# A change to a kernel

A Trainium2 kernel in raw Bass. Each change is traced through the code before it is run; then its result is given, and at the end why.

## The inputs

From the reference program:

~~~python
D_MODEL = 1024
BATCH = 1
SEQ = 512
DEPTH = 1
DEC_BATCH = 1
DEC_SEQ = 2048
PAST_LEN = 128
N_MEM = 256
BRANCH_W = 512
N_BRANCH = 3
EPS = 1e-6
GLA_HEADS = 4
GLA_DK = 64
GLA_DV = 128
GLA_RANK = 16
GLA_TAU = 16.0
GLA_CHUNK = 64
GLA_Q = GLA_HEADS * GLA_DK
GLA_V = GLA_HEADS * GLA_DV
DIFF_HEADS = 4
DIFF_HD = 64
DIFF_DV = 2 * DIFF_HD
DIFF_QK = DIFF_HEADS * 2 * DIFF_HD
DIFF_V = DIFF_HEADS * DIFF_DV
Q_BLOCK = 128
CROSS_HEADS = 4
CROSS_HD = 128
CROSS_Q = CROSS_HEADS * CROSS_HD
SPLITS = (GLA_Q, GLA_Q, GLA_V, 2 * GLA_RANK, BRANCH_W,
          DIFF_QK, DIFF_QK, DIFF_V, BRANCH_W,
          CROSS_Q, BRANCH_W, N_BRANCH * D_MODEL)
IN_COLS = GLA_Q * 2 + GLA_V + 2 * GLA_RANK + BRANCH_W + DIFF_QK * 2 + DIFF_V + BRANCH_W + CROSS_Q + BRANCH_W + N_BRANCH * D_MODEL
kernel_name = "hybrid_gla_diffattn_memxattn_encoder"
_drawn_inputs = setup_inputs
def setup_inputs(seed: int = 0) -> dict:
    key = jax.random.key(seed)
    ks = jax.random.split(key, 17)
    f32 = jnp.float32
    nrm = lambda k, s: jax.random.normal(k, s, f32)
    return {
        "x_prompt": nrm(ks[0], (BATCH, SEQ, D_MODEL)),
        "x_sample": nrm(ks[1], (DEC_BATCH, DEC_SEQ, D_MODEL)),
        "mem_prompt": nrm(ks[2], (BATCH, N_MEM, D_MODEL)),
        "mem_sample": nrm(ks[3], (DEC_BATCH, N_MEM, D_MODEL)),
        "norm_g": 1.0 + 0.02 * nrm(ks[4], (DEPTH, D_MODEL)),
        "w_in": nrm(ks[5], (DEPTH, D_MODEL, IN_COLS)) * D_MODEL ** -0.5,
        "gla_gate_w2": nrm(ks[6], (DEPTH, 2, GLA_RANK, GLA_Q)) * GLA_RANK ** -0.5,
        "gla_gate_b": 0.1 * nrm(ks[7], (DEPTH, 2, GLA_Q)),
        "gla_norm_g": 1.0 + 0.02 * nrm(ks[8], (DEPTH, GLA_DV)),
        "diff_lambda": 0.1 * nrm(ks[9], (DEPTH, 4, DIFF_HD)),
        "diff_norm_g": 1.0 + 0.02 * nrm(ks[10], (DEPTH, DIFF_DV)),
        "mem_norm_g": 1.0 + 0.02 * nrm(ks[11], (DEPTH, D_MODEL)),
        "w_mem_kv": nrm(ks[12], (DEPTH, D_MODEL, 2 * CROSS_Q)) * D_MODEL ** -0.5,
        "w_branch": nrm(ks[13], (DEPTH, N_BRANCH, BRANCH_W, D_MODEL)) * BRANCH_W ** -0.5,
        "w_out": nrm(ks[14], (DEPTH, D_MODEL, D_MODEL)) * D_MODEL ** -0.5,
        "final_norm_g": 1.0 + 0.02 * nrm(ks[15], (D_MODEL,)),
    }
def setup_inputs(seed=0):
    import zlib
    import numpy as np
    out = dict(_drawn_inputs(seed))
    spreads = {}
    factors = {'norm_g': 3.57,
     'gla_gate_b': 4.502,
     'gla_norm_g': 8.0,
     'diff_lambda': 8.0,
     'diff_norm_g': 8.0,
     'mem_norm_g': 8.0,
     'final_norm_g': 2.859}
    for name, (base, spread) in spreads.items():
        noise = np.random.default_rng([zlib.crc32(name.encode()), seed]).standard_normal(out[name].shape)
        drawn = base * np.exp(spread * noise) if base else spread * noise
        out[name] = __import__('jax').numpy.asarray(drawn.astype(out[name].dtype))
    for name, factor in factors.items():
        out[name] = (out[name] * factor).astype(out[name].dtype)
    return out
~~~

## The kernel

This version passes the check below. Parts that the changes do not touch are left out, as marked.

~~~python
import concourse.bass as bass
from concourse import mybir
from contextlib import ExitStack
import numpy as np
FP32 = mybir.dt.float32
FP32R = mybir.dt.float32r
I32 = mybir.dt.int32
ALU = mybir.AluOpType
ACT = mybir.ActivationFunctionType
AXX = mybir.AxisListType.X
P = 128
D = 1024
KT = D // P
SEQS = (512, 2048)
TOK = sum(SEQS)
# ... lines 16 to 18 left out
CH = 512
EPS = 1e-6
LAMBDA_INIT = 0.2
H = 4
GK = 64
GV = 128
RANK = 16
TAU = 16.0
W = 512
N_FEAT = 16
# ... lines 29 to 32 left out
LEVELS = (64, 32, 16, 8, 4, 2, 1)
class Mem:
    def __init__(self, nc, ctx, phase):
        self.nc, self.ctx, self.phase = nc, ctx, phase
        self.allocated = []
    def sb(self, name, shape, dtype=FP32):
        return self.ctx.enter_context(self.nc.sbuf_tensor(f"{self.phase}_{name}", shape, dtype))
    def ps(self, name, shape):
        return self.ctx.enter_context(self.nc.psum_tensor(f"{self.phase}_{name}", shape, FP32))
    def sem(self, name):
        s = self.nc.alloc_semaphore(f"{self.phase}_{name}")
        self.allocated.append(s)
        return s
# ... lines 46 to 51 left out
    def sems(self, name, n):
        return [self.sem(f"{name}{i}") for i in range(n)]
# ... lines 54 to 57 left out
class Chain:
    def __init__(self, engine, semaphore, base=0):
        self.engine, self.semaphore, self.base, self.n = engine, semaphore, base, 0
# ... lines 61 to 68 left out
    for _ in range(3):
# ... lines 70 to 76 left out
def phase_norm(nc, x_all, gains, ident_dram, hT_hi, hT_lo):
    with ExitStack() as ctx:
        m = Mem(nc, ctx, "norm")
        B = 2
# ... lines 81 to 84 left out
        ident = m.sb("ident", [P, P])
# ... lines 86 to 99 left out
        block = m.block()
# ... lines 101 to 104 left out
        def _(sp):
            sp.dma_start(gain[:, :, :], gains).then_inc(consts_in, 16)
            sp.dma_start(ident[:, :], ident_dram).then_inc(consts_in, 16)
            with sp.Fori(0, n) as i:
                for b in range(B):
                    sp.wait_ge(normed, i * B)
                    sp.dma_start(x[:, b, :], rows(x_all, i * (B * P) + b * P, P)).then_inc(x_in[b], 16)
# ... lines 112 to 131 left out
        def _(dve):
            dve.wait_ge(consts_in, 32)
            for g, (i0, i1) in enumerate(((0, n_x), (n_x, n))):
                with dve.Fori(i0, i1) as i:
                    for b in range(B):
# ... lines 137 to 145 left out
                        for j in range(2):
                            half = slice(4 * j, 4 * j + 4)
# ... lines 148 to 151 left out
        def _(pe):
            pe.wait_ge(consts_in, 32)
            with pe.Fori(0, n) as i:
                for b in range(B):
                    pe.wait_ge(normed, i * B + (b + 1))
                    pe.wait_ge(lo_ready, i * B)
                    for k in range(KT):
                        done = pe.transpose(tp[:, b, k // 4, (k % 4) * P:(k % 4 + 1) * P], xn[:, b, k * P:(k + 1) * P], ident[:, :])
                    done.then_inc(transposed, 1)
def phase_project(nc, name, hT_hi, hT_lo, first_token, n_chunks, w_stream, n_stream, w_narrow, w_values, featT, narrowT, values):
    with ExitStack() as ctx:
        m = Mem(nc, ctx, name)
        NV, NN = len(w_values), len(w_narrow)
        SLOTS, BANKS, TT, COLS = 2, 4, CH // P, W // P
# ... lines 166 to 181 left out
        stored = m.sems("stored", SLOTS)
        block = m.block()
        def resident_piece(u):
# ... lines 185 to 187 left out
            cols = slice(c * P, (c + 1) * P)
# ... lines 189 to 195 left out
        def _(sp):
# ... lines 197 to 200 left out
            with sp.Fori(0, n_chunks) as c:
                sp.wait_ge(unit_done, c * per)
                for k in range(KT):
                    cols = bass.ds(c * CH + first_token, CH)
# ... lines 205 to 223 left out
        def _(pool):
            for u in range(n_split):
                _, hi, lo = resident_piece(u)
                pool.wait_ge(hi_split, u + 1)
                pool.tensor_tensor(lo, raw[:, u % SLOTS], hi, ALU.subtract).then_inc(lo_split, 1)
            with pool.Fori(0, n_chunks) as c:
                with pool.Fori(0, n_stream // SLOTS) as i:
                    for s in range(SLOTS):
                        pool.wait_ge(hi_split, c * n_stream + i * SLOTS + (n_split + s + 1))
                        pool.tensor_tensor(w_lo[:, s], raw[:, raw_slot[s]], w_hi[:, s], ALU.subtract).then_inc(lo_split, 1)
        @block.tensor
        def _(pe):
            with pe.Fori(0, n_chunks) as c:
                for u in range(n_resident):
# ... lines 238 to 242 left out
                    for k in range(KT):
# ... lines 244 to 247 left out
                        else:
                            v, t = divmod(u - NN, TT)
                            tok = slice(t * P, (t + 1) * P)
# ... lines 251 to 263 left out
        def _(act):
            act.preload_act_table(ACT.Exp)
            with act.Fori(0, n_chunks) as c:
                for u in range(n_resident):
# ... lines 268 to 277 left out
                    act.dma_start(dst, out[:, s]).then_inc(stored[s], 16)
                with act.Fori(0, n_stream // BANKS) as i:
                    for b in range(BANKS):
# ... lines 281 to 283 left out
                        act.wait_ge(stored[s], c * (16 * out_per[s]) + i * (16 * BANKS // SLOTS) + 16 * (out_before[s] + b // SLOTS))
                        act.activation(out[:, s], acc[:, (n_resident + b) % BANKS], ACT.Copy).then_inc(evacuated, 1)
                        act.wait_ge(evacuated, unit)
                        dst = featT[bass.ds(i * BANKS + b, 1), :, bass.ds(c * CH, CH)].rearrange("o p t -> p (o t)")
                        act.dma_start(dst, out[:, s]).then_inc(stored[s], 16)
            for s in range(SLOTS):
                act.wait_ge(stored[s], n_chunks * 16 * out_per[s])
def phase_decay(nc, narrowT, w2, L_hi, L_lo):
    with ExitStack() as ctx:
        m = Mem(nc, ctx, "decay")
        B, N2 = 4, 2 * H * GK
        K = 2 * RANK + 1
# ... lines 296 to 302 left out
        glr_in = m.sems("glr_in", B)
# ... lines 304 to 308 left out
        stored = m.sems("stored", B)
        block = m.block()
        n = TOK // P // B
        @block.sync
        def _(sp):
            sp.dma_start(weights[:, :], w2).then_inc(weights_in, 16)
            with sp.Fori(0, n) as i:
                for b in range(B):
                    sp.wait_ge(logits_ready, i * B)
                    sp.dma_start(glr[0:K - 1, b], narrowT[0:K - 1, bass.ds(i * (B * P) + b * P, P)]).then_inc(glr_in[b], 16)
                for b in range(B):
                    dst = bass.ds(i * (B * P) + b * P, P)
                    sp.wait_ge(lo_ready, i * B + (b + 1))
                    sp.dma_start(L_hi[dst, :], hi[:, b].bitcast(FP32)).then_inc(stored[b], 16)
                    sp.dma_start(L_lo[dst, :], lo[:, b].bitcast(FP32)).then_inc(stored[b], 16)
            for b in range(B):
                sp.wait_ge(stored[b], n * 32)
        @block.tensor
        def _(pe):
            pe.wait_ge(weights_in, 16)
            pe.wait_ge(ones_ready, 1)
            with pe.Fori(0, n) as i:
                for b in range(B):
                    pe.wait_ge(glr_in[b], i * 16 + 16)
                    pe.wait_ge(L_ready, i * B)
                    pe.matmul(logits[:, b], glr[:, b], weights[:, :], start=True, stop=True).then_inc(logits_ready, 1)
        @block.scalar
        def _(act):
            act.preload_act_table_set("natural_log_exp_and_others")
            with act.Fori(0, n) as i:
                for b in range(B):
                    step = Chain(act, act_steps, i * (3 * B) + 3 * b)
                    act.wait_ge(logits_ready, i * B + (b + 1))
                    step(act.activation(mag[:, b], logits[:, b], ACT.Abs))
                    step(act.activation(expo[:, b], mag[:, b], ACT.Exp, scale=-1.0))
                    act.wait_ge(L_ready, i * B)
                    step(act.activation(log[:, b], expo[:, b], ACT.Ln, bias=1.0))
        @block.vector
        def _(dve):
            dve.memset(glr[K - 1:K, :, :], 1.0).then_inc(ones_ready, 1)
            with dve.Fori(0, n) as i:
                for b in range(B):
                    dve.wait_ge(act_steps, i * (3 * B) + (3 * b + 3))
                    dve.wait_ge(stored[b], i * 32)
                    dve.scalar_tensor_tensor(L[:, b], logits[:, b], 0.0, log[:, b], ALU.min, ALU.subtract).then_inc(L_ready, 1)
                    dve.wait_ge(L_ready, i * B + (b + 1))
                    dve.tensor_copy(hi[:, b], L[:, b]).then_inc(hi_ready, 1)
                    dve.wait_ge(hi_ready, i * B + (b + 1))
                    dve.tensor_tensor(lo[:, b], L[:, b], hi[:, b], ALU.subtract).then_inc(lo_ready, 1)
N_TYPES = len(LEVELS) + 2
LAST, INTER = 0, N_TYPES - 1
def gla_matrices():
    sums = np.zeros((2, P, N_TYPES, P), np.float32)
    pairs = np.zeros((2, len(LEVELS), P, P), np.int32)
    s, x = np.meshgrid(np.arange(P), np.arange(P), indexing="ij")
    sums[0, :, LAST], sums[0, :, INTER] = s > x, s <= x
    for n, half in enumerate(LEVELS):
        block, odd = x // half, (x // half) % 2 == 1
        sums[0, :, 1 + n] = np.where(odd, (block * half <= s) & (s <= x), (x < s) & (s < (block + 1) * half))
        pairs[0, n] = odd & (s // half == block - 1)
    sums[1] = sums[0, ::-1, :, ::-1]
    pairs[1] = pairs[0, :, ::-1, ::-1]
    picked = np.zeros((P, 2, len(LEVELS), P // 2), np.int32)
    for d in range(2):
        for n, half in enumerate(LEVELS):
            picked[:, d, n] = pairs[d, n].reshape(P, P // (2 * half), 2, half)[:, :, 1 - d].reshape(P, P // 2)
    return np.ascontiguousarray(sums.transpose(1, 0, 2, 3)), picked
def queries(ap, n, d):
    half = LEVELS[n]
    if len(ap.shape) == 2:
        return ap.rearrange("p (n two m) -> p n two m", two=2, m=half)[:, :, 1 - d, :]
    return ap.rearrange("p h (n two m) -> p h n two m", two=2, m=half)[:, :, :, 1 - d, :]
def phase_gla_forward(nc, featT, L_hi_dram, L_lo_dram, v_dram, sums_dram, picked_dram, diag_dram, ident_dram,
                      o_dram, qb_dram, kb_dram, decb_dram):
    with ExitStack() as ctx:
        m = Mem(nc, ctx, "glaf")
        S, PAIRS, NL = 2, H // 2, len(LEVELS)
        GROUP = 3
        LG = 4
        qk = m.sb("qk", [P, S, 4, P])
        L_hi, L_lo = (m.sb(f"L_{s}", [P, S, 2, PAIRS, P], FP32R) for s in ("hi", "lo"))
        v = m.sb("v", [P, S, H, GV])
        sums_raw = m.sb("sums_raw", [P, 2, N_TYPES * P])
        sums = m.sb("sums", [P, 2, N_TYPES * P], FP32R)
        picked = m.sb("picked", [P, 2, NL, P // 2], I32)
# ... lines 394 to 420 stand in the diff
        o_ready = m.sem("o_ready")
# ... lines 422 to 588 stand in the diff
        S, PAIRS = 2, H // 2
        qb = m.sb("qb", [P, S, PAIRS, P])
        kb = m.sb("kb", [P, S, PAIRS, P])
        dec = m.sb("dec", [P, S, PAIRS])
        v = m.sb("v", [P, S, H, GV])
        o = m.sb("o", [P, S, H * GV])
        total = m.sb("total", [P, H, GV])
        sq = m.sb("sq", [P, H, GV])
        normed_o = m.sb("normed_o", [P, S, H, GV])
        gain = m.sb("gain", [P, GV])
        ident = m.sb("ident", [P, P])
        stat = m.sb("stat", [P, 4, H])
        state = m.sb("state", [P, PAIRS, GV])
        out = m.sb("out", [P, S, H, P])
        o_ps = m.ps("o_ps", [P, S, 2, 512])
        d_ps = m.ps("d_ps", [P, S, 512])
        t_ps = m.ps("t_ps", [P, S, H, P])
        consts_in = m.sem("consts_in")
        tile_in = m.sems("tile_in", S)
        loads_started = m.sem("loads_started")
        o_done = m.sem("o_done")
        delta_done = m.sem("delta_done")
        cleared = m.sem("cleared")
        state_ready = m.sem("state_ready")
        steps = m.sem("steps")
        normed = m.sem("normed")
        turned = m.sem("turned")
        copied = m.sem("copied")
        stored = m.sems("stored", S)
        block = m.block()
        STEPS = 4 + RSQRT_STEPS
        GROUPS = [(0, SEQS[0] // P, 0), (SEQS[0] // P, TOK // P, SEQS[0])]
        def groups(engine, body):
            for group, (j0, j1, first) in enumerate(GROUPS):
                with engine.Fori(0, (j1 - j0) // S) as i:
                    for b in range(S):
                        t0 = engine.snap((first + (j1 - j0 - 1 - b) * P) - i * (S * P))
                        body(i * S + (j0 + b), i + j0 // S, b, group, t0)
        @block.sync
        def _(sp):
            sp.dma_start(gain[:, :], gain_dram).then_inc(consts_in, 16)
            sp.dma_start(ident[:, :], ident_dram).then_inc(consts_in, 16)
            def load(n, i, b, group, t0):
                sp.wait_ge(normed, i * S)
                sp.wait_ge(state_ready, i * S)
                sp.sem_inc(loads_started, 1)
                tok = bass.ds(t0, P)
                sp.dma_start(qb[:, b].rearrange("p a t -> p (a t)"), qb_dram[tok, :]).then_inc(tile_in[b], 16)
                sp.dma_start(kb[:, b].rearrange("p a t -> p (a t)"), kb_dram[tok, :]).then_inc(tile_in[b], 16)
                sp.dma_start(dec[:, b], decb_dram[tok, :]).then_inc(tile_in[b], 16)
                sp.dma_start(v[:, b].rearrange("p h v -> p (h v)"), v_dram[tok, :]).then_inc(tile_in[b], 16)
                sp.dma_start(o[:, b], o_dram[tok, :]).then_inc(tile_in[b], 16)
            groups(sp, load)
        @block.tensor
        def _(pe):
            pe.wait_ge(consts_in, 32)
            def tile(n, i, b, group, t0):
                pe.wait_ge(tile_in[b], i * 80 + 80)
                pe.wait_ge(cleared, group + 1)
                pe.wait_ge(state_ready, n)
                pe.wait_ge(normed, i * S)
                for h in range(H):
                    r = slice(GK * (h % 2), GK * (h % 2 + 1))
                    done = pe.matmul(o_ps[:, b, h % 2, h // 2 * GV:(h // 2 + 1) * GV], qb[r, b, h // 2], state[r, h // 2], start=True, stop=True)
                done.then_inc(o_done, 1)
# ... lines 654 to 656 left out
                done.then_inc(delta_done, 1)
# ... lines 658 to 661 left out
                done.then_inc(turned, 1)
            groups(pe, tile)
        @block.vector
        def _(dve):
            dve.wait_ge(consts_in, 32)
            dve.tensor_scalar(gain[:, :], gain[:, :], GK ** -0.5, None, ALU.mult).then_inc(steps, 1)
            def tile(n, i, b, group, t0):
                dve.wait_ge(o_done, n + 1)
                dve.wait_ge(delta_done, n + 1)
                for a in range(PAIRS):
                    done = dve.scalar_tensor_tensor(state[:, a], state[:, a], dec[:, b, a:a + 1], d_ps[:, b, a * GV:(a + 1) * GV], ALU.mult, ALU.add)
                done.then_inc(state_ready, 1)
# ... lines 674 to 682 left out
                dve.wait_ge(turned, i * S)
# ... lines 684 to 686 left out
            for group, (j0, j1, first) in enumerate(GROUPS):
                if group:
                    dve.wait_ge(o_done, j0)
                    dve.wait_ge(state_ready, j0)
                dve.memset(state[:, :, :], 0.0).then_inc(cleared, 1)
                dve.wait_ge(cleared, group + 1)
# ... lines 693 to 696 left out
        def _(act):
            act.preload_act_table(ACT.Exp)
            def tile(n, i, b, group, t0):
                act.wait_ge(turned, n + 1)
                act.wait_ge(stored[b], i * 16)
                act.activation(out[:, b].rearrange("p h t -> p (h t)"), t_ps[:, b].rearrange("p h t -> p (h t)"), ACT.Copy).then_inc(copied, 1)
                act.wait_ge(copied, n + 1)
                act.dma_start(oT[0:H, :, bass.ds(t0, P)].rearrange("h p t -> p h t"), out[:, b]).then_inc(stored[b], 16)
            groups(act, tile)
            for b in range(S):
                act.wait_ge(stored[b], TOK // P // S * 16)
def phase_diff(nc, name, featT, v_dram, first, T, alibi_dram, slopes_dram, lambda_dram, ident_dram, o_dram):
    with ExitStack() as ctx:
        m = Mem(nc, ctx, name)
        S, HD, G, LAG = 2, 64, 4, 5
        nq, half = T // P, min(T, 1024)
# ... lines 713 to 732 left out
        ident = m.sb("ident", [P, P])
        stat = m.sb("stat", [P, S, 10])
        MAX, NEG_MAX, SUM, RATIO = 0, 4, 6, 8
# ... lines 736 to 739 left out
        t_ps = m.ps("t_ps", [P, 2, G * P])
        oT_ps = m.ps("oT_ps", [P, G * P])
        o_ps = m.ps("o_ps", [P, G, P])
        consts_in = m.sem("consts_in")
        cleared = m.sem("cleared")
        k_in, k_hi_ready, k_ready = (m.sem(f"k_{s}") for s in ("in", "hi_ready", "ready"))
        v_in, v_hi_ready, v_ready = (m.sem(f"v_{s}") for s in ("in", "hi_ready", "ready"))
# ... lines 747 to 759 left out
        turned = m.sem("turned")
# ... lines 761 to 767 left out
        stored = m.sems("stored", 2)
        sp_passed, act_passed, dve_passed, pool_passed = (m.sem(f"{e}_passed") for e in ("sp", "act", "dve", "pool"))
# ... lines 770 to 772 left out
        block = m.block()
        class Unit:
            def __init__(self, c, u):
# ... lines 776 to 790 left out
        def turns(engine, body):
            with engine.Fori(0, BODIES) as c:
                for u in range(U):
                    body(Unit(c, u), True)
            for u in range(LAG):
                body(Unit(BODIES, u), False)
        def slot(u, c):
# ... lines 798 to 832 left out
        def _(pool):
# ... lines 834 to 844 left out
            def turn(u, has_scores):
# ... lines 846 to 857 left out
        def _(pe):
# ... lines 859 to 864 left out
            def scores(u, b):
                i, cols = keys(b)
# ... lines 867 to 899 left out
            def turn(u, has_scores):
# ... lines 901 to 918 left out
        def _(act):
# ... lines 920 to 930 left out
            def exponentials(u, b):
                i, cols = keys(b)
                s, h = (u.old_slot, u.old_h) if i else (u.slot, u.h)
                act.wait_ge(max_ready, u.n * 2 + (1 - i))
                act.sem_inc(act_passed, 1)
                act.activation(p[:, s, i, cols], p[:, s, i, cols], ACT.Exp, bias=stat[:, s, NEG_MAX + i:NEG_MAX + i + 1],
                               scale=one(slopes, h + 1)[:, 1:2], accum_out=parts[:, s, i, b % halves:b % halves + 1]).then_inc(p_ready, 1)
# ... lines 938 to 1081 left out
def phase_cross(nc, featT, kT_dram, v_dram, ident_dram, o_dram):
    with ExitStack() as ctx:
        m = Mem(nc, ctx, "cross")
        S, HD = 2, P
# ... lines 1086 to 1093 left out
        ident = m.sb("ident", [P, P])
# ... lines 1095 to 1097 left out
        t_ps = m.ps("t_ps", [P, 2, 2, 512])
        o_ps = m.ps("o_ps", [P, S, H, HD])
# ... lines 1100 to 1106 left out
        turned = m.sem("turned")
# ... lines 1108 to 1110 left out
        stored = m.sems("stored", S)
        block = m.block()
        GROUPS = [(g, j0 // S, j1 // S) for g, (j0, j1) in enumerate([(0, SEQS[0] // P), (SEQS[0] // P, TOK // P)])]
# ... lines 1114 to 1119 left out
        def _(sp):
            sp.dma_start(ident[:, :], ident_dram).then_inc(consts_in, 16)
            for g in range(2):
                rows_of = slice(g * N_MEM, (g + 1) * N_MEM)
                sp.dma_start(kT[:, g], kT_dram[:, :, rows_of].rearrange("h p s -> p h s")).then_inc(consts_in, 16)
                sp.dma_start(v[:, g], v_dram[rows_of, :].rearrange("(n p) v -> p n v", p=P)).then_inc(consts_in, 16)
            def load(n, i, b, g):
                sp.wait_ge(scores_done, i * S)
                sp.dma_start(q[:, b], featT[CQ_BLOCK:CQ_BLOCK + H, :, bass.ds(n * P, P)].rearrange("h p t -> p h t")).then_inc(q_in[b], 16)
            tiles(sp, load)
# ... lines 1130 to 1187 left out
def phase_heads(nc, diff_o, cross_o, gains_dram, ident_dram, oT):
    with ExitStack() as ctx:
        m = Mem(nc, ctx, "heads")
        S, NO = 2, 2
# ... lines 1192 to 1194 left out
        ident = m.sb("ident", [P, P])
        stat = m.sb("stat", [P, 4, H])
        out = m.sb("out", [P, S, NO, H * P])
        t_ps = m.ps("t_ps", [P, S, NO, H * P])
# ... lines 1199 to 1202 left out
        turned = m.sem("turned")
        copied = m.sem("copied")
        stored = m.sems("stored", S)
        block = m.block()
# ... lines 1207 to 1209 left out
        def _(sp):
            sp.dma_start(gain[:, :], gains_dram).then_inc(consts_in, 16)
            sp.dma_start(ident[:, :], ident_dram).then_inc(consts_in, 16)
            for g, (t0, t1) in enumerate(((0, SEQS[0]), (SEQS[0], TOK))):
                heads = diff_o[g][2 * CH:, :].rearrange("(h t) v -> t h v", h=H)
                with sp.Fori(0, (t1 - t0) // P // S) as i:
                    for b in range(S):
                        sp.wait_ge(turned, i * S + t0 // P)
                        sp.dma_start(o[:, b, 0], heads[bass.ds(i * (S * P) + b * P, P)]).then_inc(o_in[b], 16)
                        sp.dma_start(o[:, b, 1].rearrange("p h v -> p (h v)"), cross_o[bass.ds(i * (S * P) + (b * P + t0), P), :]).then_inc(o_in[b], 16)
# ... lines 1220 to 1262 left out
def phase_merge(nc, x_all, hT_hi, hT_lo, oT, w_z, w_gb, w_o, final_gain, ident_dram, y):
    with ExitStack() as ctx:
        m = Mem(nc, ctx, "merge")
        S, NZ, NG, NO, NB, WT = 2, 12, 24, KT, 3, W // P
# ... lines 1267 to 1281 left out
        ident = m.sb("ident", [P, P])
# ... lines 1283 to 1299 left out
        turned = m.sem("turned")
# ... lines 1301 to 1303 left out
        block = m.block()
# ... lines 1305 to 1356 left out
        def split_hi(act, c, n, s, kt, free=True):
# ... lines 1358 to 1407 left out
        def _(pool):
            def low(c, n, s, kt):
                pool.wait_ge(hi_split, c * UNITS + n + 1)
                pool.tensor_tensor(w_lo[:, s, 0:kt], raw[:, s, 0:kt], w_hi[:, s, 0:kt], ALU.subtract).then_inc(lo_split, 1)
            with pool.Fori(0, NC) as c:
                for first, count, kt in ((0, NZ, KT), (NZ, NG, RAW), (COMB, NO, KT)):
                    with pool.Fori(0, count // S) as i:
                        for s in range(S):
                            low(c, i * S + (first + s), s, kt)
# ... lines 1417 to 1516 left out
    featT, glrT = scratch("featT", N_FEAT, P, TOK), scratch("glrT", P, TOK)
    memkT, mem_v = scratch("memkT", H, P, MEM), scratch("mem_v", MEM, W)
    gla_v, diff_v = scratch("gla_v", TOK, W), scratch("diff_v", TOK, W)
    L_hi, L_lo = scratch("L_hi", TOK, W), scratch("L_lo", TOK, W)
# ... lines 1521 to 1552 left out
    sums, picked = gla_matrices()
# ... lines 1554 to 1591 left out
~~~

## The check

Each version is built for the chip and then run in the instruction-level simulator with its race detector on. The run must end, and the outputs must be finite and agree with the reference within bounds. A version can fail by a data race, a semaphore race, a deadlock, NaN or inf, wrong values, a read of memory that it has not written, or a refusal by the build. The simulator fills memory that was never written with NaN and refuses most reads of bytes that still belong to an earlier tile.

## Change 1, to the kernel above

~~~diff
--- before.py
+++ after.py
@@ -394,27 +394,27 @@
         diag = m.sb("diag", [P, P])
         ident = m.sb("ident", [P, P])
         X = m.sb("X", [P, 2, PAIRS, N_TYPES, P])
-        Q = m.sb("Q", [P, 2, PAIRS, N_TYPES - 1, P])
-        K = m.sb("K", [P, 2, PAIRS, N_TYPES - 1, P])
+        Q = m.sb("Q", [P, S, 2, PAIRS, N_TYPES - 1, P])
+        K = m.sb("K", [P, S, 2, PAIRS, N_TYPES - 1, P])
         k_tok = m.sb("k_tok", [P, 2, PAIRS, P])
-        att = m.sb("att", [P, 2, PAIRS, P])
+        att = m.sb("att", [P, S, 2, PAIRS, P])
         o = m.sb("o", [P, S, H * GV])
         state = m.sb("state", [P, PAIRS, GV])
-        z_ps = m.ps("z_ps", [P, 3, 512])
-        att_ps = m.ps("att_ps", [P, 2, LG, PAIRS, P // 2])
-        o_ps = m.ps("o_ps", [P, 2, 512])
-        td_ps = m.ps("td_ps", [P, 2, PAIRS, P])
-        t_ps, d_ps = td_ps[:, 0], td_ps[:, 1]
+        dec = m.sb("dec", [P, S, 2, PAIRS])
+        z_ps = m.ps("z_ps", [P, 2, 512])
+        att_ps = m.ps("att_ps", [P, 2, 2, LG, PAIRS, P // 2])
+        otd_ps = m.ps("otd_ps", [P, 2, 2, PAIRS, P])
+        o_ps, d_ps, t_ps = otd_ps[:, :, 0], otd_ps[:, 0, 1], otd_ps[:, 1, 1]
         consts_in = m.sem("consts_in")
-        loads_started = m.sem("loads_started")
         sums_ready = m.sem("sums_ready")
         qk_in, L_in, v_in = (m.sems(n, S) for n in ("qk_in", "L_in", "v_in"))
         z_done = m.sem("z_done")
         x_ready = m.sem("x_ready")
-        mixed = m.sem("mixed")
+        dec_ready = m.sem("dec_ready")
+        q_mixed = m.sem("q_mixed")
+        k_mixed = m.sem("k_mixed")
         pairs_done = m.sem("pairs_done")
         picked_done = m.sem("picked_done")
-        picks_started = m.sem("picks_started")
         turned = m.sem("turned")
         k_ready = m.sem("k_ready")
         o_done = m.sem("o_done")
@@ -422,167 +422,272 @@
         delta_done = m.sem("delta_done")
         state_ready = m.sem("state_ready")
         cleared = m.sem("cleared")
-        stored = m.sems("stored", S)
-        back_stored = m.sem("back_stored")
-        dec = m.sb("dec", [P, PAIRS])
-        dec_ready = m.sem("dec_ready")
+        stored, qb_stored, dec_stored = (m.sems(n, S) for n in ("stored", "qb_stored", "dec_stored"))
+        kb_stored = m.sem("kb_stored")
+        sp_passed, dve_passed, pool_passed = (m.sem(f"{e}_passed") for e in ("sp", "dve", "pool"))
         block = m.block()
-        Z, NGR = 2 * PAIRS, -(-NL // LG)
-        PG, PK = 1 + 2 * NGR, 1 + 2 * NL
-        TILES = [(0, SEQS[0] // P), (SEQS[0] // P, TOK // P)]
+        N, Z, ZU = TOK // P, 2 * PAIRS, 2 * PAIRS * (N_TYPES // GROUP)
+        E, PICKED0, X0 = 1 + 2 * NL, 4, 1
+        GROUPS = ((0, 1, 2), (3, 4, 5, 6), (7, 8, 9, 10), (11, 12, 13, 14))
+        NG = len(GROUPS)
+        second = SEQS[0] // P
+        class Tile:
+            def __init__(self, i, c):
+                self.n, self.b, self.turn = i * S + c, c % S, i + c // S
+        def turns(engine, body, first_too=True):
+            body(Tile(0, 0), Tile(0, 1), None, False)
+            for i0, i1 in ((0, second // S - 1), (second // S - 1, second // S), (second // S, N // S - 1)):
+                with engine.Fori(i0, i1) as i:
+                    for c in (1, 2):
+                        body(Tile(i, c), Tile(i, c + 1), Tile(i, c - 1), i1 == second // S and c == 2)
+            body(Tile(0, N - 1), None, Tile(0, N - 2), False)
+        def place(e):
+            g = next(g for g, events in enumerate(GROUPS) if e in events)
+            return g % 2, (e + 1 if g == 0 else e - GROUPS[g][0])
         @block.sync
         def _(sp):
             for dst, src in ((sums_raw, sums_dram), (picked, picked_dram), (diag, diag_dram), (ident, ident_dram)):
                 sp.dma_start(dst[tuple(slice(None) for _ in dst.shape)], src).then_inc(consts_in, 16)
-            with sp.Fori(0, TOK // P // S) as i:
-                for b in range(S):
-                    sp.wait_ge(delta_done, i * S)
-                    sp.sem_inc(loads_started, 1)
-                    tok = bass.ds(i * (S * P) + b * P, P)
-                    sp.dma_start(L_hi[:, b].rearrange("p d a c -> p (d a c)").bitcast(FP32), L_hi_dram[tok, :]).then_inc(L_in[b], 16)
-                    sp.dma_start(L_lo[:, b].rearrange("p d a c -> p (d a c)").bitcast(FP32), L_lo_dram[tok, :]).then_inc(L_in[b], 16)
-                    sp.dma_start(qk[:, b], featT[0:4, :, tok].rearrange("n p t -> p n t")).then_inc(qk_in[b], 16)
-                    sp.dma_start(v[:, b].rearrange("p h v -> p (h v)"), v_dram[tok, :]).then_inc(v_in[b], 16)
+            def load(t, free):
+                tok = bass.ds(t.n * P, P)
+                if free:
+                    sp.wait_ge(z_done, (t.n - 1) * ZU)
+                    sp.sem_inc(sp_passed, 1)
+                sp.dma_start(L_hi[:, t.b].rearrange("p d a c -> p (d a c)").bitcast(FP32), L_hi_dram[tok, :]).then_inc(L_in[t.b], 16)
+                sp.dma_start(L_lo[:, t.b].rearrange("p d a c -> p (d a c)").bitcast(FP32), L_lo_dram[tok, :]).then_inc(L_in[t.b], 16)
+                if free:
+                    sp.wait_ge(pairs_done, (t.n - 2) * NG + 1)
+                    sp.sem_inc(sp_passed, 1)
+                sp.dma_start(qk[:, t.b], featT[0:4, :, tok].rearrange("n p t -> p n t")).then_inc(qk_in[t.b], 16)
+                if free:
+                    sp.wait_ge(delta_done, t.n - 1)
+                    sp.sem_inc(sp_passed, 1)
+                sp.dma_start(v[:, t.b].rearrange("p h v -> p (h v)"), v_dram[tok, :]).then_inc(v_in[t.b], 16)
+            for c in range(S):
+                load(Tile(0, c), False)
+            with sp.Fori(0, N // S - 1) as i:
+                for c in range(S):
+                    load(Tile(i, S + c), True)
         @block.tensor
         def _(pe):
             pe.wait_ge(consts_in, 64)
             pe.wait_ge(sums_ready, 1)
-            def tile(j, i, b, group):
-                pe.wait_ge(L_in[b], i * 32 + 32)
-                for d in range(2):
-                    for a in range(PAIRS):
-                        pe.wait_ge(x_ready, j * Z + (d * PAIRS + a))
-                        for g in range(N_TYPES // GROUP):
-                            cols = slice(g * GROUP * P, (g + 1) * GROUP * P)
-                            for n, half in enumerate((L_hi, L_lo)):
-                                done = pe.matmul(z_ps[:, g, 0:GROUP * P], half[:, b, d, a], sums[:, d, cols],
-                                                 start=n == 0, stop=n == 1)
-                        done.then_inc(z_done, 1)
-                pe.wait_ge(qk_in[b], i * 16 + 16)
-                pe.wait_ge(picked_done, j * PK)
+            def decay_sums(t, k):
+                d, a, c = k // (ZU // 2), k // 3 % PAIRS, k % 3
+                if k == 0:
+                    pe.wait_ge(L_in[t.b], t.turn * 32 + 32)
+                pe.wait_ge(x_ready, t.n * ZU + (k - 1 + X0))
+                for n, half in enumerate((L_hi, L_lo)):
+                    done = pe.matmul(z_ps[:, k % 2, 0:GROUP * P], half[:, t.b, d, a], sums[:, d, c * GROUP * P:(c + 1) * GROUP * P],
+                                     start=n == 0, stop=n == 1)
+                done.then_inc(z_done, 1)
+            def pairs(t, e):
+                bank, slot = place(e)
+                if e == 0:
+                    pe.wait_ge(qk_in[t.b], t.turn * 16 + 16)
+                if e in (1, 1 + NL):
+                    pe.wait_ge(q_mixed, t.n * Z + (PAIRS if e == 1 else Z))
+                    pe.wait_ge(k_mixed, t.n * Z + (PAIRS if e == 1 else Z))
+                for n, events in enumerate(GROUPS):
+                    if e == events[0]:
+                        pe.wait_ge(picked_done, t.n * E + (PICKED0 + (GROUPS[n - 2][-1] + 1 - (E if n < 2 else 0))))
                 for h in range(H):
                     r = slice(GK * (h % 2), GK * (h % 2 + 1))
-                    done = pe.matmul(att_ps[:, h % 2, h // 2].rearrange("p a t -> p (a t)"),
-                                     qk[r, b, PAIRS + h // 2], qk[r, b, h // 2], start=True, stop=True)
-                done.then_inc(pairs_done, 1)
-                for d in range(2):
-                    pe.wait_ge(mixed, j * Z + (d + 1) * PAIRS)
-                    for g in range(NGR):
-                        pe.wait_ge(picked_done, j * PK + (1 + d * NL + LG * g))
-                        for n in range(LG * g, min(LG * g + LG, NL)):
-                            for h in range(H):
-                                r = slice(GK * (h % 2), GK * (h % 2 + 1))
-                                done = pe.matmul(att_ps[:, h % 2, n % LG, h // 2], K[r, d, h // 2, 1 + n],
-                                                 queries(Q[r, d, h // 2, n], n, d), start=True, stop=True)
-                        done.then_inc(pairs_done, 1)
-                    pe.wait_ge(k_ready, j * 2 + d)
-                    pe.wait_ge(state_ready, j)
-                    for a in range(PAIRS):
-                        done = pe.transpose(t_ps[:, a], K[:, d, a, LAST], ident[:, :])
-                    done.then_inc(turned, 1)
-                pe.wait_ge(v_in[b], i * 16 + 16)
-                pe.wait_ge(picked_done, j * PK + PK)
+                    if e == 0:
+                        done = pe.matmul(att_ps[:, h % 2, bank, 0:PAIRS].rearrange("p l a t -> p l (a t)")[:, h // 2],
+                                         qk[r, t.b, PAIRS + h // 2], qk[r, t.b, h // 2], start=True, stop=True)
+                    else:
+                        d, n = divmod(e - 1, NL)
+                        done = pe.matmul(att_ps[:, h % 2, bank, slot, h // 2], K[r, t.b, d, h // 2, 1 + n],
+                                         queries(Q[r, t.b, d, h // 2, n], n, d), start=True, stop=True)
+                if any(e == events[-1] for events in GROUPS):
+                    done.then_inc(pairs_done, 1)
+            def turn_keys(t, d):
+                pe.wait_ge(k_ready, t.n * 2 + d)
+                pe.wait_ge(o_ready, t.n)
+                for a in range(PAIRS):
+                    done = pe.transpose(t_ps[:, a], K[:, t.b, d, a, LAST], ident[:, :])
+                done.then_inc(turned, 1)
+            def output(t, group):
+                pe.wait_ge(v_in[t.b], t.turn * 16 + 16)
+                pe.wait_ge(picked_done, t.n * E + (E + PICKED0))
                 pe.wait_ge(cleared, group + 1)
-                pe.wait_ge(state_ready, j)
-                pe.wait_ge(o_ready, j)
+                pe.wait_ge(state_ready, t.n)
+                pe.wait_ge(o_ready, t.n)
+                pe.wait_ge(k_ready, t.n * 2 + 2)
                 for h in range(H):
                     r = slice(GK * (h % 2), GK * (h % 2 + 1))
-                    cols = slice(h // 2 * GV, (h // 2 + 1) * GV)
-                    pe.matmul(o_ps[:, h % 2, cols], att[:, h % 2, h // 2], v[:, b, h], start=True, stop=False)
-                    done = pe.matmul(o_ps[:, h % 2, cols], Q[r, 0, h // 2, INTER - 1], state[r, h // 2], start=False, stop=True)
+                    pe.matmul(o_ps[:, h % 2, h // 2], att[:, t.b, h % 2, h // 2], v[:, t.b, h], start=True, stop=False)
+                    done = pe.matmul(o_ps[:, h % 2, h // 2], Q[r, t.b, 0, h // 2, INTER - 1], state[r, h // 2], start=False, stop=True)
                 done.then_inc(o_done, 1)
-                pe.wait_ge(k_ready, j * 2 + 2)
                 for h in range(H):
                     r = slice(GK * (h % 2), GK * (h % 2 + 1))
-                    done = pe.matmul(d_ps[r, h // 2], k_tok[:, 0, h // 2, r], v[:, b, h], start=True, stop=True)
+                    done = pe.matmul(d_ps[r, h // 2], k_tok[:, 0, h // 2, r], v[:, t.b, h], start=True, stop=True)
                 done.then_inc(delta_done, 1)
-            for group, (j0, j1) in enumerate(TILES):
-                with pe.Fori(j0 // S, j1 // S) as i:
-                    for b in range(S):
-                        j = i * S + b
-                        tile(j, i, b, group)
+            group = [0]
+            def turn(t, behind, before, new_group):
+                for e in range(E):
+                    if behind and e < ZU:
+                        decay_sums(behind, e)
+                    pairs(t, e)
+                    if e == GROUPS[0][-1]:
+                        if before:
+                            output(before, group[0])
+                        group[0] += new_group
+                    if e == 1 + NL:
+                        turn_keys(t, 0)
+                turn_keys(t, 1)
+            for k in range(ZU):
+                decay_sums(Tile(0, 0), k)
+            turns(pe, turn)
+            output(Tile(0, N - 1), 1)
         @block.scalar
         def _(act):
             act.preload_act_table(ACT.Exp)
-            with act.Fori(0, TOK // P // S) as i:
-                for b in range(S):
-                    j = i * S + b
-                    for d in range(2):
-                        for a in range(PAIRS):
-                            act.wait_ge(z_done, j * Z + (d * PAIRS + a + 1))
-                            if d == 0 and a == 0:
-                                act.wait_ge(mixed, j * Z)
-                                act.wait_ge(state_ready, j)
-                            if d == 1 and a == 0:
-                                act.wait_ge(back_stored, j * 48)
-                            act.activation(X[:, d, a].rearrange("p (g t) x -> p g (t x)", g=3), z_ps[:, :, 0:GROUP * P], ACT.Exp,
-                                           scale=1.0 / TAU).then_inc(x_ready, 1)
-                    act.wait_ge(x_ready, j * Z + Z)
-                    act.activation(dec[:, :], X[:, 1, :, INTER, 0], ACT.Copy).then_inc(dec_ready, 1)
-                    for d in range(2):
-                        act.wait_ge(turned, j * 2 + (d + 1))
-                        if d == 0:
-                            act.wait_ge(delta_done, j)
-                        act.activation(k_tok[:, d].rearrange("p a s -> p (a s)"), t_ps.rearrange("p a s -> p (a s)"), ACT.Copy).then_inc(k_ready, 1)
-                    act.wait_ge(k_ready, j * 2 + 2)
-                    tok = bass.ds(i * (S * P) + b * P, P)
-                    act.dma_start(kb_dram[tok, :], k_tok[:, 1].rearrange("p a s -> p (a s)")).then_inc(back_stored, 16)
-                    act.wait_ge(mixed, j * Z + Z)
-                    act.dma_start(qb_dram[tok, :].rearrange("p (a t) -> p a t", a=PAIRS), Q[:, 1, :, INTER - 1]).then_inc(back_stored, 16)
-                    act.wait_ge(dec_ready, j + 1)
-                    act.dma_start(decb_dram[tok, :], dec[:, :]).then_inc(back_stored, 16)
-                    act.wait_ge(o_done, j + 1)
-                    act.wait_ge(stored[b], i * 16)
-                    act.activation(o[:, b].rearrange("p (a z v) -> p z a v", z=2, v=GV),
-                                   o_ps[:, :, 0:PAIRS * GV].rearrange("p z (a v) -> p z a v", v=GV), ACT.Copy).then_inc(o_ready, 1)
-                    act.wait_ge(o_ready, j + 1)
-                    act.dma_start(o_dram[tok, :], o[:, b]).then_inc(stored[b], 16)
+            act.sem_inc(x_ready, X0)
+            def exponentials(t, k):
+                d, a, c = k // (ZU // 2), k // 3 % PAIRS, k % 3
+                act.wait_ge(z_done, t.n * ZU + (k + 1))
+                if c == 0 and (not isinstance(t.n, int) or t.n):
+                    act.wait_ge(q_mixed, (t.n - 1) * Z + (k // 3 + 1))
+                    act.wait_ge(k_mixed, (t.n - 1) * Z + (k // 3 + 1))
+                    act.wait_ge(dec_ready, t.n)
+                act.activation(X[:, d, a, c * GROUP:(c + 1) * GROUP].rearrange("p t x -> p (t x)"), z_ps[:, k % 2, 0:GROUP * P], ACT.Exp,
+                               scale=1.0 / TAU).then_inc(x_ready, 1)
+            def whole_decays(t):
+                act.wait_ge(x_ready, t.n * ZU + (ZU + X0))
+                if not isinstance(t.n, int) or t.n >= S:
+                    act.wait_ge(state_ready, t.n - 1)
+                act.wait_ge(dec_stored[t.b], t.turn * 16)
+                act.activation(dec[:, t.b, 0], X[:, 0, :, INTER, P - 1], ACT.Copy)
+                act.activation(dec[:, t.b, 1], X[:, 1, :, INTER, 0], ACT.Copy).then_inc(dec_ready, 1)
+            def store_backward(t):
+                act.wait_ge(q_mixed, t.n * Z + Z)
+                tok = bass.ds(t.n * P, P)
+                act.dma_start(qb_dram[tok, :].rearrange("p (a t) -> p a t", a=PAIRS), Q[:, t.b, 1, :, INTER - 1]).then_inc(qb_stored[t.b], 16)
+                act.wait_ge(dec_ready, t.n + 1)
+                act.dma_start(decb_dram[tok, :], dec[:, t.b, 1]).then_inc(dec_stored[t.b], 16)
+            def take_keys(t, d):
+                act.wait_ge(turned, t.n * 2 + (d + 1))
+                if d == 0:
+                    act.wait_ge(delta_done, t.n)
+                else:
+                    act.wait_ge(kb_stored, t.n * 16)
+                act.activation(k_tok[:, d].rearrange("p a s -> p (a s)"), t_ps.rearrange("p a s -> p (a s)"), ACT.Copy).then_inc(k_ready, 1)
+            def store_keys(t):
+                act.wait_ge(k_ready, t.n * 2 + 2)
+                act.dma_start(kb_dram[bass.ds(t.n * P, P), :], k_tok[:, 1].rearrange("p a s -> p (a s)")).then_inc(kb_stored, 16)
+            def output(t):
+                act.wait_ge(o_done, t.n + 1)
+                act.wait_ge(state_ready, t.n + 1)
+                act.wait_ge(stored[t.b], t.turn * 16)
+                act.activation(o[:, t.b].rearrange("p (a z v) -> p z a v", z=2, v=GV), o_ps, ACT.Copy).then_inc(o_ready, 1)
+                act.wait_ge(o_ready, t.n + 1)
+                act.dma_start(o_dram[bass.ds(t.n * P, P), :], o[:, t.b]).then_inc(stored[t.b], 16)
+            def turn(t, behind, before, new_group):
+                def exponentials_behind(part):
+                    for k in range(3 * part, 3 * part + 3):
+                        if behind:
+                            exponentials(behind, k)
+                store_backward(t)
+                exponentials_behind(0)
+                if before:
+                    output(before)
+                exponentials_behind(1)
+                take_keys(t, 0)
+                exponentials_behind(2)
+                exponentials_behind(3)
+                if behind:
+                    whole_decays(behind)
+                take_keys(t, 1)
+                store_keys(t)
+            for k in range(ZU):
+                exponentials(Tile(0, 0), k)
+            whole_decays(Tile(0, 0))
+            turns(act, turn)
+            output(Tile(0, N - 1))
+            act.wait_ge(kb_stored, N * 16)
             for b in range(S):
-                act.wait_ge(stored[b], TOK // P // S * 16)
-            act.wait_ge(back_stored, TOK // P * 48)
+                for s in (stored, qb_stored, dec_stored):
+                    act.wait_ge(s[b], N // S * 16)
+        def mix_waits(engine, t, k):
+            engine.wait_ge(x_ready, t.n * ZU + (3 * k + 3 + X0))
+            if k == 0:
+                engine.wait_ge(qk_in[t.b], t.turn * 16 + 16)
+                if not isinstance(t.n, int) or t.n >= S:
+                    engine.wait_ge(o_done, t.n - 1)
+        @block.gpsimd
+        def _(pool):
+            def mix(t, k):
+                d, a = divmod(k, PAIRS)
+                mix_waits(pool, t, k)
+                pool.sem_inc(pool_passed, 1)
+                pool.tensor_tensor(K[:, t.b, d, a], X[:, d, a, 0:N_TYPES - 1],
+                                   qk[:, t.b, PAIRS + a].unsqueeze(1).broadcast_to([P, N_TYPES - 1, P]), ALU.mult).then_inc(k_mixed, 1)
+            def turn(t, behind, before, new_group):
+                if behind:
+                    for k in range(Z):
+                        mix(behind, k)
+            for k in range(Z):
+                mix(Tile(0, 0), k)
+            turns(pool, turn)
         @block.vector
         def _(dve):
             dve.wait_ge(consts_in, 64)
             dve.tensor_copy(sums[:, :, :], sums_raw[:, :, :]).then_inc(sums_ready, 1)
-            for group, (j0, j1) in enumerate(TILES):
-                if group:
-                    dve.wait_ge(o_done, j0)
-                    dve.wait_ge(state_ready, j0)
-                dve.memset(state[:, :, :], 0.0).then_inc(cleared, 1)
-                dve.wait_ge(cleared, group + 1)
-                with dve.Fori(j0 // S, j1 // S) as i:
-                    for b in range(S):
-                        j = i * S + b
-                        dve.wait_ge(qk_in[b], i * 16 + 16)
-                        dve.wait_ge(o_done, j)
-                        for d in range(2):
-                            for a in range(PAIRS):
-                                if d == 1 and a == 0:
-                                    dve.wait_ge(back_stored, j * 48)
-                                dve.wait_ge(x_ready, j * Z + (d * PAIRS + a + 1))
-                                shape = [P, N_TYPES - 1, P]
-                                dve.tensor_tensor(K[:, d, a], X[:, d, a, 0:N_TYPES - 1],
-                                                  qk[:, b, PAIRS + a].unsqueeze(1).broadcast_to(shape), ALU.mult)
-                                dve.tensor_tensor(Q[:, d, a], X[:, d, a, 1:N_TYPES],
-                                                  qk[:, b, a].unsqueeze(1).broadcast_to(shape), ALU.mult).then_inc(mixed, 1)
-                            if d == 0:
-                                dve.wait_ge(pairs_done, j * PG + 1)
-                                dve.tensor_tensor(att[:, :, :, :], att_ps[:, :, 0:PAIRS].rearrange("p z l a t -> p z l (a t)"),
-                                                  diag[:, :].unsqueeze(1).unsqueeze(1).broadcast_to([P, 2, PAIRS, P]), ALU.mult).then_inc(picked_done, 1)
-                            for n in range(NL):
-                                dve.wait_ge(picked_done, j * PK + (1 + d * NL + n))
-                                dve.wait_ge(pairs_done, j * PG + (1 + d * NGR + n // LG + 1))
-                                dve.sem_inc(picks_started, 1)
-                                half = LEVELS[n]
-                                shape = [P, H, P // 2 // half, half]
-                                dve.copy_predicated(queries(att[:, :, :, :].rearrange("p z a t -> p (z a) t"), n, d),
-                                                    picked[:, d, n].rearrange("p (n m) -> p n m", m=half).unsqueeze(1).broadcast_to(shape),
-                                                    att_ps[:, :, n % LG].rearrange("p z a (n m) -> p z a n m", m=half)).then_inc(picked_done, 1)
-                        dve.wait_ge(delta_done, j + 1)
-                        dve.wait_ge(o_done, j + 1)
-                        for a in range(PAIRS):
-                            done = dve.scalar_tensor_tensor(state[:, a], state[:, a], X[:, 0, a, INTER, P - 1:P], d_ps[:, a], ALU.mult, ALU.add)
-                        done.then_inc(state_ready, 1)
+            dve.sem_inc(picked_done, PICKED0)
+            dve.memset(state[:, :, :], 0.0).then_inc(cleared, 1)
+            def mix(t, k):
+                d, a = divmod(k, PAIRS)
+                mix_waits(dve, t, k)
+                if k == PAIRS:
+                    dve.wait_ge(qb_stored[t.b], t.turn * 16)
+                dve.sem_inc(dve_passed, 1)
+                dve.tensor_tensor(Q[:, t.b, d, a], X[:, d, a, 1:N_TYPES],
+                                  qk[:, t.b, a].unsqueeze(1).broadcast_to([P, N_TYPES - 1, P]), ALU.mult).then_inc(q_mixed, 1)
+            def take_diagonal(t):
+                dve.wait_ge(pairs_done, t.n * NG + 1)
+                if not isinstance(t.n, int) or t.n >= S:
+                    dve.wait_ge(o_done, t.n - 1)
+                dve.sem_inc(dve_passed, 1)
+                dve.tensor_tensor(att[:, t.b], att_ps[:, :, 0, 0:PAIRS].rearrange("p z l a t -> p z l (a t)"),
+                                  diag[:, :].unsqueeze(1).unsqueeze(1).broadcast_to([P, 2, PAIRS, P]), ALU.mult).then_inc(picked_done, 1)
+            def pick(t, e):
+                d, n = divmod(e - 1, NL)
+                bank, slot = place(e)
+                dve.wait_ge(picked_done, t.n * E + (e + PICKED0))
+                dve.wait_ge(pairs_done, t.n * NG + (1 + next(g for g in range(NG) if e in GROUPS[g])))
+                dve.sem_inc(dve_passed, 1)
+                half = LEVELS[n]
+                dve.copy_predicated(queries(att[:, t.b].rearrange("p z a t -> p (z a) t"), n, d),
+                                    picked[:, d, n].rearrange("p (n m) -> p n m", m=half).unsqueeze(1).broadcast_to([P, H, P // 2 // half, half]),
+                                    att_ps[:, :, bank, slot].rearrange("p z a (n m) -> p z a n m", m=half)).then_inc(picked_done, 1)
+            def advance(t, new_group):
+                dve.wait_ge(delta_done, t.n + 1)
+                dve.wait_ge(o_done, t.n + 1)
+                dve.wait_ge(dec_ready, t.n + 1)
+                dve.wait_ge(state_ready, t.n)
+                for a in range(PAIRS):
+                    done = dve.scalar_tensor_tensor(state[:, a], state[:, a], dec[:, t.b, 0, a:a + 1], d_ps[:, a], ALU.mult, ALU.add)
+                done.then_inc(state_ready, 1)
+                if new_group:
+                    dve.wait_ge(state_ready, t.n + 1)
+                    dve.memset(state[:, :, :], 0.0).then_inc(cleared, 1)
+            def turn(t, behind, before, new_group):
+                def mix_behind(k):
+                    if behind:
+                        mix(behind, k)
+                take_diagonal(t)
+                for n, events in enumerate(GROUPS):
+                    for e in events:
+                        if e:
+                            pick(t, e)
+                    if n == 0 and before:
+                        advance(before, new_group)
+                    mix_behind(n)
+            for k in range(Z):
+                mix(Tile(0, 0), k)
+            turns(dve, turn)
 def phase_gla_backward(nc, v_dram, o_dram, qb_dram, kb_dram, decb_dram, gain_dram, ident_dram, oT):
     with ExitStack() as ctx:
         m = Mem(nc, ctx, "glab")
~~~

### Trace

1. Hunks in diff order.
- Buffers: `Q`, `K` and `att` gain a slot axis S=2, and `dec` becomes [P,S,2,PAIRS]. `z_ps` goes from 3 banks to 2, `att_ps` has 2×2 banks, and `otd_ps` has 2 banks shared by `o_ps`, `d_ps` and `t_ps`.
- Semaphores: `mixed` becomes `q_mixed` and `k_mixed`. `back_stored` splits into `qb_stored`, `dec_stored` and `kb_stored`. The `*_passed` counters are only incremented.
- Constants: N=20, Z=4, ZU=2·2·(9//3)=12, E=15, PICKED0=4, X0=1, NG=4. `Tile`, `turns` and `place` are new.
- SP: per-buffer load waits.
- PE: `decay_sums` of the next tile interleaved with `pairs` of this one, plus `turn_keys` and `output` of the tile before.
- ACT: the same pipeline, with `exponentials_behind` in four parts of three.
- Pool: new, K products. DVE: Q products, picks, state.

2. Space. PSUM: 2+4+2 = 8 banks of 2 KiB, exactly the eight the Trainium skill gives in its PSUM page. SBUF: Q and K are 32768 bytes each, X 18432, the two sums 18432, the rest about 32 KiB, so roughly 132 KiB per partition. It fits. Pool's operands `K`, `X` and `qk` are all SBUF, so the new engine touches no PSUM.

3. Tile numbering. `turns` runs t=0 alone. Loop (0,1) gives t=1,2, loop (1,2) gives t=3,4, loop (2,9) gives t=5..18, and t=19 comes last. `new_group` is true only at i=1, c=2, where t=4 and before=3. DVE then advances with tile 3 and clears. PE uses `group[0]`=0 for tile 3's output and 1 afterwards. All 20 tiles are covered once and the second clear falls on the right tile.

4. Is `att_ps` reused early? `place(0)` is bank 0, and the diagonal takes slots 0:2. Events 1 and 2 take slots 2 and 3; later groups take 0..3 in alternate banks. PE waits per group on `picked_done`: 15t+0, 15t+4, 15t+7, 15t+11. With the 4 added at the start, 15t means events 0..10 of the previous tile are picked (its last bank-0 group), and 15t+7 means events 0..2 of this tile. Each wait covers the last reader of its bank.

5. `otd_ps` bank sharing. ACT's `output` waits `act.wait_ge(state_ready, t.n + 1)`, so DVE's `d_ps` read of that tile is over. PE's `turn_keys` waits `o_ready` t.n and `k_ready` 2t+d. PE's `output` waits `state_ready` t.n, `o_ready` t.n and `k_ready` 2t+2. No two engines are in those banks together.

6. `z_ps` count. `x_ready` starts at 1 and rises once per exponential. PE for item k of tile n waits `t.n * ZU + (k - 1 + X0)` = 12n+k, which means 12n+k−1 exponentials finished. The last needed is item k−2, the former user of bank k%2. In the prologue k=0 waits 0, k=1 waits 1 (met by the `sem_inc`), and k=2 waits 2, the first exponential. ACT runs exponentials(0,k) with no other new wait, so twelve items pass and `x_ready` is 13.

7. First turn, PE, t=0, behind=1. For each e the order is `decay_sums(behind, e)`, `pairs(t, e)`, and only then `if e == 1 + NL: turn_keys(t, 0)`, with 1+NL=8.
 - e=0: needs `x_ready`≥12, held.
 - e=1: 13, held; then `q_mixed` and `k_mixed` ≥2.
 - e=2: 14; e=7: 19; e=8: 12+8 = 20.
 So PE must see `x_ready`=20 before it can issue the first transposes that raise `turned` to 1.

8. First turn, ACT, t=0. `store_backward` waits `q_mixed`≥4 and `dec_ready`≥1, both reachable from the prologue mixes and `whole_decays`. `exponentials_behind(0)` does k=0..2 and takes `x_ready` to 16. There is no `before`. `exponentials_behind(1)` does k=3..5 and takes it to 19. Then `take_keys(t, 0)` executes `act.wait_ge(turned, t.n * 2 + (d + 1))`, which is `turned`≥1. Item k=6 is in `exponentials_behind(2)`, after that wait.

9. Can anything break this? PE stands at `x_ready`≥20 with the value at 19. ACT stands at `turned`≥1 with the value at 0. Only ACT's exponentials (and the one starting `sem_inc`) raise `x_ready`; only PE's `turn_keys` raises `turned`, and its two calls both follow the blocked wait in PE's stream. The Trainium skill's TensorE page lets only LDWEIGHTS be pulled ahead and keeps matmuls in program order; a transpose is a matmul there. Neither z bank helps: k=8 writes bank 0, whose previous item k=6 has not been exponentiated. In fact k=6 was computed into bank 0 at e=6 and waits for ACT. The cycle is closed in turn 0, with no dependence on timing.

10. Did the earlier waits of e≤7 block first? e=3 needs `picked_done`≥4, held. e=7 needs 7, from DVE's diagonal and picks 1 and 2 after `pairs_done`=1. e=8's pairs need all four mixes of tile 0, whose inputs exist, but stand behind the blocked wait anyway. So the machine does arrive at step 9.

11. SP, for the remaining places. Load of tile 2 rewrites `qk[:, 0]` after `pairs_done`≥1. Readers are PE e=0, DVE's Q mixes and Pool's K mixes of tile 0. DVE is covered: e=2 needs `x_ready`≥14, and ACT gets there only after `q_mixed`≥4 in `store_backward`. Pool is covered only to `k_mixed`≥2, from e=1; mixes k=2 and k=3 also read `qk[:, t.b, PAIRS + a]`. No printed line orders those two before the DMA. This is a possible overlap, in the same first turn, and the Pool product is the slower of the two by the Trainium skill's GPSIMD page. The L load (`z_done`) and the v load (`delta_done`) are each behind their last reader.

12. DVE and stores. Q slot reuse waits `o_done` t.n−1 and, at k=2, `qb_stored`. `dec` waits `state_ready` and `dec_stored`. `k_tok[:, 1]` waits `kb_stored`. These close.

13. Weighing. Two faults stand. The unordered Pool read of `qk` against SP's reload could be reported before the stall, since the reload is released at e=2. Whether it shows depends on when the two accesses meet or how they are tracked. The circular wait between PE's `x_ready`≥20 and ACT's `turned`≥1 is certain on every schedule. The expected failure is a deadlock in the first turn of the forward GLA phase, with a data race on `qk` as the alternative.

Verdict before the run: it deadlocks (chance of passing: 3 in 100).

### Result

The version failed with a data race.

~~~text
RaceCondition: Single-core race (core 0)
WRITE(glaf_qk) without proper synchronization with prior op READ(glaf_qk) which is Pool instruction #105, but this WRITE is only synchronized with Pool instructions through #104. The current op is SDMA packets on HWDGE queue of SP (qSPDynamicHW) engines 0,1,2,3,4,5,6,7,8,9,10,11,12,13,14,15 (#294 on engine 0).
Prior Instruction I-3935 :  PL TensorTensor out=[dt.float32@glaf_K_set+2048:[[8192, 128], [1, 1024]]] in=[dt.float32@glaf_X_set+2304:[[4608, 128], [1, 1024]], dt.float32@glaf_qk_set+256:[[1024, 128], [0, 8], [1, 128]]] op=AluOpType.mult  update:S[glaf_k_mixed]++1
Current Instruction I-2067 :  SP DMACopy out=[dt.float32@glaf_qk_set:[[1024, 128], [128, 4], [1, 128]], R64[SP_bcreg0_lo:SP_bcreg0_hi]] in=[dt.float32@scratch_featT_set:R[SP_tmp_2065][[2560, 128], [327680, 4], [1, 128]], R64[SP_bcreg0_lo:SP_bcreg0_hi]] queue=qSPDynamicHW mode=Copy oob_is_err=True cce_op=AluOpType.bypass single_packet=False ant_dge_precooked=True  update:S[glaf_qk_in0]+=16
~~~

## Trying a fix

Step 11 found it: Pool #105, `glaf_qk_set+256`, is mix k=2; SP's reload reaches #104. The reload needs all four K mixes, stated for Q too. Step 9's `turned` cycle also needs cutting; `state_ready` stops at 19 while ACT's last `output` wants 20, so `advance` is added.

~~~diff
--- before.py
+++ after.py
@@ -458,4 +458,6 @@
                 if free:
                     sp.wait_ge(pairs_done, (t.n - 2) * NG + 1)
+                    sp.wait_ge(q_mixed, (t.n - 1) * Z)
+                    sp.wait_ge(k_mixed, (t.n - 1) * Z)
                     sp.sem_inc(sp_passed, 1)
                 sp.dma_start(qk[:, t.b], featT[0:4, :, tok].rearrange("n p t -> p n t")).then_inc(qk_in[t.b], 16)
@@ -595,6 +597,6 @@
                     output(before)
                 exponentials_behind(1)
+                exponentials_behind(2)
                 take_keys(t, 0)
-                exponentials_behind(2)
                 exponentials_behind(3)
                 if behind:
@@ -689,4 +691,5 @@
                 mix(Tile(0, 0), k)
             turns(dve, turn)
+            advance(Tile(0, N - 1), False)
 def phase_gla_backward(nc, v_dram, o_dram, qb_dram, kb_dram, decb_dram, gain_dram, ident_dram, oT):
     with ExitStack() as ctx:
~~~

The reload of tile n now waits for 4(n−1) mixes of each kind, which do not depend on that reload. ACT finishes items 6 to 8 before `turned`, so `x_ready` reaches 22 where PE needs 20; item 8 is issued before the transposes. The final `advance` lifts `state_ready` to 20. No buffer grows. The remaining risk is an unseen ordering gap in the new pipeline or a left-out line. Chance of passing: 85 in 100.

The patched version passed the check.

The check confirms the three edits together; no run tested one alone, and the patched version was not run on a chip. The race is cured by the `k_mixed` wait. The `q_mixed` wait adds no order: PE's `x_ready` ≥ 14 at e=2 already follows ACT's `q_mixed` ≥ 4. The ACT swap gives up taking the first turned keys before items 6 to 8; the change otherwise stands. The printed lines show no other place to mend.

## Why change 1 failed

The deciding rule is in the code and the message: every reader must be ordered before the overwrite, on each engine that reads. Before the change DVE made both K and Q, and SP's load waited for `delta_done, i * S`, behind every reader of the slot.

The stall has its own rule: a wait must not stand ahead of the work that its signal depends on. Likewise a count must be able to reach what is waited for: DVE's `advance` had only tiles 0 to 18, one short of ACT's last `output`.

A chip is exposed to the race too: by the Trainium skill's DMA page the DMA engines do not wait on semaphores, so any wait stands on the issuing sequencer, and no wait of SP's covers these two reads. Whether wrong values come out there was not tried.

The trace in hindsight. Step 11 found the exact pair and counted it correctly. Step 13 went wrong: "Whether it shows depends on when the two accesses meet or how they are tracked", and it ranked the stall first as certain. The missing wait is just as independent of timing, and step 11's own figures place the reload's release at e=2, six events before the stall at e=8. The printed order settled the ranking.

The deadlock of steps 7 to 9 recounts correctly but never showed in a run of its own. The patched version lacks it, since ACT now does items 6 to 8 before `take_keys(t, 0)`.

Step 3's "All 20 tiles are covered once" is false for the state, and step 5 leaned on `act.wait_ge(state_ready, t.n + 1)` without asking whether 20 is reached. DVE advances only `before`, so `state_ready` ended at 19. The patched version adds `advance(Tile(0, N - 1), False)`.

To carry over. When a product moves to another engine and a buffer's reload wait is loosened, check that the wait covers the last reader on each engine, and do not rank a race below a stall when the waits release both of its accesses before the stall is reached.
